# A change to a kernel

A Trainium2 kernel in raw Bass. Each change is traced through the code before it is run; then its result is given, and at the end why.

## The inputs

From the reference program:

~~~python
D_MODEL = 1024
BATCH = 1
SEQ = 256
DEPTH = 1
NORM_EPS = 1e-5
ATT_HEAD_DIM = 128
ATT_HEADS_PER_GROUP = 4
DILATED_GROUPS = ((128, 1), (512, 4), (2048, 16))
N_ATT_GROUPS = len(DILATED_GROUPS)
N_ATT_HEADS = N_ATT_GROUPS * ATT_HEADS_PER_GROUP
ATT_OUT_WIDTH = ATT_HEADS_PER_GROUP * ATT_HEAD_DIM
REL_BUCKETS = 32
REL_MAX_DIST = 2048
RET_HEADS = 4
RET_DK = 128
RET_DV = 256
RET_CHUNK = 128
ROPE_BASE = 10000.0
PROJ_SPLITS = (
    N_ATT_HEADS * ATT_HEAD_DIM, N_ATT_HEADS * ATT_HEAD_DIM, N_ATT_HEADS * ATT_HEAD_DIM,
    RET_HEADS * RET_DK, RET_HEADS * RET_DK,
    RET_HEADS * RET_DV, RET_HEADS * RET_DV,
    D_MODEL, D_MODEL,
)
PROJ_WIDTH = sum(PROJ_SPLITS)
PROJ_OFFSETS = tuple(int(v) for v in np.cumsum(PROJ_SPLITS)[:-1])
N_EXPERTS = 32
TOP_K = 4
D_EXPERT = 1024
SWIGLU_LIMIT = 7.0
SWIGLU_ALPHA = 1.702
MOE_BLOCK = 256
kernel_name = "hybrid_dilated_retention_moe_block"
_drawn_inputs = setup_inputs
def setup_inputs(seed: int = 0) -> dict:
    key = jax.random.key(seed)
    ks = jax.random.split(key, 16)
    D = D_MODEL
    nrm = jax.random.normal
    ret_w = RET_HEADS * RET_DV
    return {
        "x": nrm(ks[0], (BATCH, SEQ, D), jnp.float32),
        "norm_mix_g": 1.0 + 0.02 * nrm(ks[1], (DEPTH, D), jnp.float32),
        "w_in": nrm(ks[2], (DEPTH, D, PROJ_WIDTH), jnp.float32) * D ** -0.5,
        "rel_bias": 0.5 * nrm(ks[3], (REL_BUCKETS, N_ATT_HEADS), jnp.float32),
        "w_att_branch": nrm(ks[4], (DEPTH, ATT_OUT_WIDTH, D), jnp.float32) * ATT_OUT_WIDTH ** -0.5,
        "w_ret_branch": nrm(ks[5], (DEPTH, ret_w, D), jnp.float32) * ret_w ** -0.5,
        "w_out": nrm(ks[6], (DEPTH, D, D), jnp.float32) * D ** -0.5,
        "norm_ffn_g": 1.0 + 0.02 * nrm(ks[7], (DEPTH, D), jnp.float32),
        "w_router": nrm(ks[8], (DEPTH, D, N_EXPERTS), jnp.float32) * D ** -0.5,
        "b_router": 0.01 * nrm(ks[9], (DEPTH, N_EXPERTS), jnp.float32),
        "w1": nrm(ks[10], (DEPTH, N_EXPERTS, D, 2 * D_EXPERT), jnp.float32) * D ** -0.5,
        "b1": 0.01 * nrm(ks[11], (DEPTH, N_EXPERTS, 2 * D_EXPERT), jnp.float32),
        "w2": nrm(ks[12], (DEPTH, N_EXPERTS, D_EXPERT, D), jnp.float32) * D_EXPERT ** -0.5,
        "b2": 0.01 * nrm(ks[13], (DEPTH, N_EXPERTS, D), jnp.float32),
        "norm_final_g": 1.0 + 0.02 * nrm(ks[14], (D,), jnp.float32),
    }
def setup_inputs(seed=0):
    import zlib
    import numpy as np
    out = dict(_drawn_inputs(seed))
    spreads = {}
    factors = {'b1': 8.0, 'b2': 8.0, 'norm_final_g': 2.874}
    for name, (base, spread) in spreads.items():
        noise = np.random.default_rng([zlib.crc32(name.encode()), seed]).standard_normal(out[name].shape)
        drawn = base * np.exp(spread * noise) if base else spread * noise
        out[name] = jnp.asarray(drawn.astype(out[name].dtype))
    for name, factor in factors.items():
        out[name] = (out[name] * factor).astype(out[name].dtype)
    return out
~~~

## The kernel

This version passes the check below. Parts that the changes do not touch are left out, as marked.

~~~python
from contextlib import ExitStack
import numpy as np
import concourse.bass as bass
from concourse import mybir
ALU = mybir.AluOpType
ACT = mybir.ActivationFunctionType
AX = mybir.AxisListType
F32 = mybir.dt.float32
F32R = mybir.dt.float32r
BF16 = mybir.dt.bfloat16
I32 = mybir.dt.int32
U32 = mybir.dt.uint32
P = 128
D = 1024
T = 256
KC = D // P
TT = T // P
EPS = 1e-5
HALF = 512
SLOTS = 4
GROUPS = 3
N_ATT_HEADS = SLOTS * GROUPS
WINDOWS = ((128, 1), (512, 4), (2048, 16))
# ... lines 24 to 29 stand in the diff
TOP_K = 4
F = 1024
CAP = 64
FQ = F // P
# ... lines 34 to 46 left out
BIAS_ROWS = 3 * N_EXP
# ... lines 48 to 58 left out
def host_constants():
    f = np.float32
    p = np.arange(P)
    t = np.arange(T)
    ident = np.eye(P, dtype=f)
    inv = (f(10000.0) ** (-np.arange(0, P, 2, dtype=f) / f(P))).astype(f)
    ang = (t.astype(f)[:, None] * inv[None]).astype(f)
    cos = np.repeat(np.cos(ang).T, 2, axis=0).astype(f)
    sin = np.repeat(np.sin(ang).T, 2, axis=0).astype(f) * np.where(p % 2, f(1.0), f(-1.0))[:, None]
    log_g = np.log(1.0 - 2.0 ** (-5.0 - np.arange(RH)))
    dist = t[None, :] - p[:, None]
    decay = np.where(dist[:, None] >= 0, np.exp(np.maximum(dist, 0)[:, None] * log_g[None, :, None]), 0.0)
    decay = (decay * P ** -0.5).astype(f).reshape(P, RH * T)
    before = (p[:, None] < p[None, :]).astype(f)
    ones = np.ones((P, P), f)
    slot = np.tile(np.arange(1, CAP + 1, dtype=f), (P, 2))
    own = (np.arange(P)[:, None] % N_EXP == np.arange(P)[None, :] % N_EXP).astype(f)
    early = np.concatenate([cos, sin], axis=1)
    lasting = np.concatenate([ident, before, ones, slot, own], axis=1)
    d = 255 - np.arange(384)
    exact = REL_BUCKETS // 2
    large = exact + (np.log(np.maximum(d, 1).astype(f) / f(exact)) / f(np.log(REL_MAX_DIST / exact))
                     * f(REL_BUCKETS - exact)).astype(np.int32)
    bucket = np.where(d < exact, np.maximum(d, 0), np.minimum(large, REL_BUCKETS - 1))
    onehot = (np.arange(REL_BUCKETS)[:, None] == bucket[None]).astype(f)
    mask = np.zeros((N_ATT_HEADS, 384), f)
    for g, (window, dilation) in enumerate(WINDOWS):
# ... lines 86 to 97 stand in the diff
        def sem(name):
            return ctx.enter_context(nc.semaphore(name))
        ps = ctx.enter_context(nc.psum_tensor("ps", [P, 8, HALF], F32))
        psf = ps[:, :, :].rearrange("p b n -> p (b n)")
        def bank(b, n=1):
            return psf[:, b * HALF:(b + n) * HALF]
        w1_ring = sb("w1_ring", [P, KC, 2 * F])
        w1_ring_end = nc.sbuf_base
        w2_ring = sb("w2_ring", [P, FQ, D])
        w1_flat = w1_ring[:, :, :].rearrange("p k n -> p (k n)")
        w2_flat = w2_ring[:, :, :].rearrange("p k n -> p (k n)")
        win = [w1_flat[:, b * KC * HALF:(b + 1) * KC * HALF].rearrange("p (k n) -> p k n", k=KC)
               for b in range(W_BUFS)]
        w_parts = nc.alloc_sbuf_tensor_at("w_parts", [P, UNITS, 2, 2, HALF], F32R, offset=w1_ring_end - 4 * UNITS * 4 * HALF)
        A_W = sb("A_W", [P, 8192])
        hT_at = nc.sbuf_base - 4 * 8192 + 4 * 5120
        A_PT = sb("A_PT", [P, 2304])
        mergedT_hi = nc.alloc_sbuf_tensor_at("mergedT_hi", [P, KC, T], F32R, offset=nc.sbuf_base - 4 * 2048)
        x_parts = nc.alloc_sbuf_tensor_at("x_parts", [P, 3 * TT, D], BF16, offset=nc.sbuf_base - 4 * 2048)
        gr = sb("gr", [P, TT, D])
        mergedT_lo = nc.alloc_sbuf_tensor_at("mergedT_lo", [P, KC, T], F32R, offset=nc.sbuf_base - 4 * TT * D)
        attT_hi = sb("attT_hi", [P, SLOTS, T], F32R)
        xb = sb("xb", [P, TT, D])
        hT_apart = (nc.sbuf_base - 4 * TT * D - hT_at) // 4
        hT_both = nc.alloc_sbuf_tensor_at("hT_both", [P, hT_apart + KC * T], F32R, offset=hT_at)
        hT_hi = hT_both[:, 0:KC * T].rearrange("p (k t) -> p k t", k=KC)
        hT_lo = hT_both[:, hT_apart:hT_apart + KC * T].rearrange("p (k t) -> p k t", k=KC)
        xb_and_att = nc.alloc_sbuf_tensor_at("xb_and_att", [P, 2 * UNIT_WORDS], F32, offset=nc.sbuf_base - 4 * UNIT_WORDS)
        A_ATT = sb("A_ATT", [P, UNIT_WORDS])
        A_QK = sb("A_QK", [P, 2 * UNIT_WORDS])
        retT_hi = nc.alloc_sbuf_tensor_at("retT_hi", [P, KC, T], F32R, offset=nc.sbuf_base - 4 * 8192)
        retT_lo = nc.alloc_sbuf_tensor_at("retT_lo", [P, KC, T], F32R, offset=nc.sbuf_base - 4 * 6144)
        gain = sb("gain", [P, D])
        attT_lo = nc.alloc_sbuf_tensor_at("attT_lo", [P, SLOTS, T], F32R, offset=nc.sbuf_base - 4 * D)
        lasting = sb("lasting", [P, 5 * P])
        before_bf = sb("before_bf", [P, P], BF16)
        ones_bf = sb("ones_bf", [P, P], BF16)
# ... lines 135 to 141 stand in the diff
        bias_sb = sb("bias_sb", [P, 2 * F + D], BF16)
        ident = lasting[:, 0:P]
        slot_ids = lasting[:, 3 * P:4 * P]
        own = lasting[:, 4 * P:5 * P]
# ... lines 146 to 152 left out
        vA = A_W[:, 0:3072].rearrange("p (t n) -> p t n", t=TT)
        vR = A_W[:, 3072:5120].rearrange("p (t n) -> p t n", t=TT)
        wout = A_W[:, 0:8192].rearrange("p (k n) -> p k n", k=KC)
        rel_sb = A_W[0:REL_BUCKETS, 7168:7168 + N_ATT_HEADS]
        onehot_sb = A_W[0:REL_BUCKETS, 7200:7584]
        mask_sb = A_W[0:N_ATT_HEADS, 7584:7968]
# ... lines 159 to 165 left out
        merged = gr[:, :, :].rearrange("p a n -> p (a n)").rearrange("p (h t n) -> p h t n", h=2, t=TT)
        wret = w2_flat.rearrange("p (h k n) -> p h k n", h=2, k=KC)
        xT = [A_W[:, 5120 - 1024 * t:6144 - 1024 * t].rearrange("p (k q) -> p k q", k=KC) for t in range(TT)]
        junk = w2_flat[:, 0:D]
# ... lines 170 to 177 stand in the diff
        gates = route[:, 128:192].rearrange("p (t c) -> p t c", t=TT)
        s_one = route[:, 192:256].bitcast(BF16).rearrange("p (t s) -> p t s", t=TT)
        s_onef = route[:, 256:320]
        sel1 = route[:, 320:320 + CAP // 2].bitcast(BF16)
# ... lines 182 to 189 stand in the diff
        scale_rows = A_W[:, 4608:5120].rearrange("p (k s) -> p k s", k=KC)
        gl = A_W[:, 5120:5632]
        ul = A_W[:, 5632:6144]
        sg = A_W[:, 6144:6656]
# ... lines 194 to 196 left out
        s_w = A_W[:, 6656:6912].rearrange("p (t s) -> p t s", t=TT)
        sc_w = A_W[:, 6912:7168]
        actT = A_W[:, 7168:7680]
        y_sb = A_W[:, 7680:8192]
        last_actT = A_W[:, 0:512]
        last_y = A_W[:, 512:1024]
        last_sc = A_W[:, 1024:1024 + T]
        bias = bias_sb[0:BIAS_ROWS, :]
        bias_f = w2_flat[0:BIAS_ROWS, 4096:7168]
        mask_bf = sb("mask_bf", [P, TT, N_EXP], BF16)
# ... lines 207 to 235 left out
        s_small = sem("router_loaded")
# ... lines 237 to 249 left out
        s_sq = sem("squares_summed")
# ... lines 251 to 288 left out
        s_wo = sem("w_out_done")
        s_x2 = sem("residual_ready")
# ... lines 291 to 295 left out
        s_lg = sem("logits_done")
        s_tk = sem("top_values_ready")
        s_tke = sem("gate_exps_done")
        s_mask = sem("routing_masks_ready")
        s_pos = sem("positions_done")
        s_table = sem("routing_tables_ready")
        s_bload = sem("biases_loaded")
        s_bias = sem("bias_parts_rounded")
        s_rest_b = sem("bias_rests_ready")
        s_fin = sem("final_ready")
# ... lines 306 to 311 stand in the diff
        s_lo = sem("residual_low_parts")
        s_bf = sem("bf16_tables_ready")
        class Steps:
            def __init__(self, name):
# ... lines 316 to 347 left out
        first_units = [A_ATT[:, :], w1_part(0), w1_part(1), A_W[:, 0:UNIT_WORDS]]
        FIRST_PAIR = 26
        def hidden_columns(row, c):
            return row.rearrange("p (g q c j) -> p g c q j", g=2, c=2, j=W2_ROWS)[:, c // 2, c % 2]
# ... lines 352 to 357 left out
        def w1_both(e, u):
            rows = PAIR_ROWS * P
            return w1[bass.ds(e, 1), u // 2 * rows:(u // 2 + 1) * rows, :].rearrange("e (p j) n -> p (e j) n", j=PAIR_ROWS)
        def w2_source(e, u):
            return w2_both(e)[:, u * W2_ROWS:(u + 1) * W2_ROWS, :]
        def w2_both(e):
            return w2[bass.ds(e, 1), :, :].rearrange("e (p j) n -> p (e j) n", j=FQ)
        HALF_UNITS = 3
        OUT_DONE = LAST_BRANCH + KC - 1
        ONE_SHOT = A_W[:, 0:UNIT_WORDS]
# ... lines 368 to 433 left out
        def x_part(part, t):
            return x_parts[:, (0, 1, 2, 4, 3, 5)[2 * part + t], :]
# ... lines 436 to 449 left out
        def _(sp):
# ... lines 451 to 464 left out
            for g in range(1, 17):
                load_win(g)
                if g == 1:
                    sp.dma_start(lasting[:, P:5 * P], c_lasting[:, P:5 * P]).then_inc(s_last, 16)
                    sp.dma_start(rel_sb, rel_bias).then_inc(s_biasin, 16)
                    sp.dma_start(onehot_sb, c_onehot).then_inc(s_biasin, 16)
                    sp.dma_start(mask_sb, c_mask).then_inc(s_biasin, 16)
# ... lines 472 to 479 left out
                if g == 2:
                    for part in range(3):
                        rows = slice(part * N_EXP, (part + 1) * N_EXP)
                        sp.dma_start(bias_f[rows, 0:2 * F], b1).then_inc(s_bload, 16)
                        sp.dma_start(bias_f[rows, 2 * F:2 * F + D], b2).then_inc(s_bload, 16)
# ... lines 485 to 500 left out
            sp.dma_start(wout[:, 5:8, :], w_out[5 * P:D, :].rearrange("(k p) n -> p k n", p=P)).then_inc(s_woutb, 16)
# ... lines 502 to 517 left out
            sp.wait_ge(s_x2, 2 * TT)
# ... lines 519 to 540 left out
            for n, (e, u) in enumerate(((N_EXP - 2, 0), (N_EXP - 2, 1), (N_EXP - 1, 0))):
# ... lines 542 to 550 left out
            sp.wait_ge(s_lo, 2 * TT)
            sp.dma_start(gain[:, :], bass.AP(g_final.tensor, 0, [[0, P], [1, D]])).then_inc(s_gain, 16)
# ... lines 553 to 555 left out
            with sp.If(n > 0):
                with sp.Fori(0, n) as i:
                    sp.wait_ge(s_scattered, i + N_EXP + 1)
                    e = sp.value_load(list_i[0:1, bass.ds(i + 32, 1)], min_val=0, max_val=N_EXP - 1)
# ... lines 560 to 563 left out
            for n, (t, h, cols) in enumerate(HALVES):
# ... lines 565 to 568 left out
        def _(pool):
# ... lines 570 to 573 left out
            pool.tensor_copy(before_bf[:, :], lasting[:, P:2 * P]).then_inc(s_bf, 1)
            pool.wait_ge(s_bload, 96)
            for c in range(3):
                cols = slice(c * D, (c + 1) * D)
                if c:
                    pool.wait_ge(s_bias, 4 * c)
                pool.tensor_copy(bias[:, cols], bias_f[:, cols]).then_inc(s_bias, 1)
                for part in (1, 2):
                    rows = slice(part * N_EXP, (part + 1) * N_EXP)
                    pool.wait_ge(s_bias, 4 * c + part)
                    pool.tensor_tensor(bias_f[rows, cols], bias_f[rows, cols], bias[rows, cols], ALU.subtract)\
                        .then_inc(s_rest_b, 1)
                    pool.wait_ge(s_rest_b, 3 * c + part)
                    pool.tensor_copy(bias[rows, cols], bias_f[rows, cols]).then_inc(s_bias, 1)
                rows = slice(2 * N_EXP, 3 * N_EXP)
                pool.wait_ge(s_bias, 4 * c + 3)
                pool.tensor_tensor(bias_f[rows, cols], bias_f[rows, cols], bias[rows, cols], ALU.subtract)\
                    .then_inc(s_rest_b, 1)
                pool.wait_ge(s_rest_b, 3 * c + 3)
                pool.tensor_copy(bias[rows, cols], bias_f[rows, cols]).then_inc(s_bias, 1)
# ... lines 594 to 600 stand in the diff
                pool.wait_ge(s_mid, m + 1)
                pool.tensor_tensor(x_part(2, t)[:, cols], rest[:, h], x_part(1, t)[:, cols], ALU.subtract)\
# ... lines 603 to 609 stand in the diff
            pool.tensor_tensor(rs_rest, rstd, rs_parts[:, 0, :], ALU.subtract).then_inc(s_rsp, 1)
            pool.wait_ge(s_rsp, 2)
# ... lines 612 to 617 stand in the diff
            rest_part(0)
            rest_part(1)
            low_part(2)
            low_part(3)
# ... lines 622 to 626 left out
        def _(act):
            def store_projection(g):
# ... lines 629 to 637 left out
                elif g < 11:
                    act.activation(vA[:, :, (g - 8) * HALF:(g - 7) * HALF], ps[:, b:b + 2, :], ACT.Copy).then_inc(s_proje, 1)
                elif g < 13:
                    act.activation(vR[:, :, (g - 11) * HALF:(g - 10) * HALF], ps[:, b:b + 2, :], ACT.Copy).then_inc(s_proje, 1)
                elif g < 15:
                    act.activation(gr[:, :, (g - 13) * HALF:(g - 12) * HALF], ps[:, b:b + 2, :], ACT.Silu).then_inc(s_proje, 1)
                else:
                    to = (gateA, gateR)[(g - 15) // 2][:, :, (g - 15) % 2 * HALF:((g - 15) % 2 + 1) * HALF]
# ... lines 646 to 664 left out
            for t in range(TT):
# ... lines 666 to 668 left out
                act.activation(gr[:, 0, :], xb[:, t, :], ACT.Square, accum_out=ssq[:, t:t + 1]).then_inc(s_sq, 1)
            act.wait_ge(s_sq, TT)
            act.activation(rstd, ssq, ACT.Sqrt, bias=eps_col, scale=1.0 / D).then_inc(s_root, 1)
            def high_tokens(b):
                act.wait_ge(s_ht, b + 1)
                act.wait_ge(s_gcol, 1)
                for c in range(2 * b, 2 * b + 2):
                    last = act.activation(hT_hi[:, c, :], ps[:, 4 + b, (c % 2) * T:(c % 2 + 1) * T], ACT.Copy,
                                          scale=gmix_col[:, c:c + 1])
                last.then_inc(s_hte, 1)
# ... lines 679 to 687 left out
            act.activation(xn[:, 1, HALF:D], xb[:, 1, HALF:D], ACT.Copy, scale=rstd[:, 1:2]).then_inc(s_ha, 1)
# ... lines 689 to 693 left out
            high_tokens(3)
            store_and_split(0)
            act.dma_start(decay, c_decay.rearrange("p (h i) -> p h i", h=RH)).then_inc(s_decay, 16)
            act.dma_start(wr_sb[:, :, :].rearrange("p (u j) e -> p u j e", j=PAIR_ROWS),
# ... lines 698 to 704 stand in the diff
            store_and_split(1)
            act.wait_ge(s_tabd, 1)
            act.dma_start(scratch, tab_sb).then_inc(s_tab, 16)
            store_and_split(2)
            act.wait_ge(s_tab, 16)
            act.dma_start(toep, bass.AP(scratch.tensor, 0, [[1, P], [384, N_ATT_HEADS], [1, T]])).then_inc(s_toep, 16)
            for g in range(3, 5):
                store_and_split(g)
            def exps(s):
                act.wait_ge(s_max, s + 1)
                act.activation(probs[:, s % 2, :, 0:P], probs[:, s % 2, :, 0:P], ACT.Exp,
                               bias=negmax[:, 2 * s:2 * s + 1], accum_out=denom[:, 2 * s:2 * s + 1]).then_inc(s_exp, 1)
                act.activation(probs[:, s % 2, :, P:384], probs[:, s % 2, :, P:384], ACT.Exp,
                               bias=negmax[:, 2 * s + 1:2 * s + 2],
                               accum_out=denom[:, 2 * s + 1:2 * s + 2]).then_inc(s_exp, 1)
# ... lines 720 to 773 left out
            for k in range(UNITS, KC):
                high_out(k)
            def high_part(n):
                t, h, cols = HALVES[n]
                act.wait_ge(s_x2, n + 1)
                act.activation(x_part(0, t)[:, cols], x2[:, t, cols], ACT.Copy).then_inc(s_hi, 1)
            def root_mean_square(t):
                act.activation(bank(4, 2), x2[:, t, :], ACT.Square, accum_out=ssq2[:, t:t + 1]).then_inc(s_sq, 1)
                act.wait_ge(s_sq, TT + t + 1)
                act.activation(rstd[:, t:t + 1], ssq2[:, t:t + 1], ACT.Sqrt, bias=eps_col, scale=1.0 / D)\
                    .then_inc(s_root, 1)
            def middle_part(n):
                t, h, cols = HALVES[n]
                act.wait_ge(s_rest, (n + 2) % 4 + 1)
                act.activation(x_part(1, t)[:, cols], rest[:, h], ACT.Copy).then_inc(s_mid, 1)
            act.activation(warm, warm, ACT.Sqrt)
            high_part(0)
            high_part(1)
            for h in range(2):
                act.wait_ge(s_xt, h + 1)
                act.activation(xT[0][:, 4 * h:4 * h + 4, :].rearrange("p k q -> p (k q)"), bank(h), ACT.Copy)\
# ... lines 795 to 810 stand in the diff
                                   ACT.Copy).then_inc(s_res, 1)
            store_residual(0)
            def sigmoid(s, i):
                act.wait_ge(s.g, i + 1)
# ... lines 815 to 842 left out
            for t in range(TT):
                act.wait_ge(*((s_scattered, N_EXP + 1) if t else (s_first, 1)))
                act.activation(junk, bank(4 + 2 * t, 2), ACT.Square, accum_out=ssum[:, t:t + 1]).then_inc(s_sq, 1)
                act.wait_ge(s_sq, 2 * TT + t + 1)
                act.activation(ssum[:, t:t + 1], ssum[:, t:t + 1], ACT.Sqrt, bias=eps_col, scale=1.0 / D)\
                    .then_inc(s_root, 1)
        @block.tensor
        def _(pe):
# ... lines 851 to 854 left out
                        mm = pe.transpose(ps[:, first_bank + c // 2, o:o + P], src[:, t, c * P:(c + 1) * P], ident)
                    if c % 2:
                        mm.then_inc(done, 1)
            def keep_busy(count, n=P):
# ... lines 859 to 865 stand in the diff
            keep_busy(49, 72)
            def transpose_tokens(b):
                for c in range(2 * b, 2 * b + 2):
# ... lines 869 to 875 left out
            keep_busy(4)
            def tokens_both(k):
                row = hT_both[:, k * T:(k + 1) * T]
                return bass.AP(row.tensor, row.offset, [row.ap[0], [hT_apart, 2], [1, T]])
            def project(g, behind_first_row=None):
# ... lines 881 to 887 left out
                for u in range(UNITS):
                    pe.wait_ge(s_wl, UNITS * g + u + 1)
                    for kk in range(2):
                        k = 2 * u + kk
                        first, last = k == 0, k == KC - 1
                        hi, lo = w_parts[:, u, 0, kk, :], w_parts[:, u, 1, kk, :]
                        if g < 8:
                            for c in range(4):
# ... lines 896 to 898 left out
                                mm = pe.matmul(o[:, 0, :], wl, hT_hi[:, k, :], start=False, stop=last,
                                               skip_group_check=True)
                        else:
                            for t in range(TT):
# ... lines 903 to 905 left out
                                mm = pe.matmul(bank(b + t), hl, hi, start=False, stop=last)
# ... lines 907 to 1047 left out
            def add_out(k, t, half):
                mh, ml = mergedT_hi[:, k, t * P:(t + 1) * P], mergedT_lo[:, k, t * P:(t + 1) * P]
                _, wh, wl = wout_views(k)
                cols = slice(half * HALF, (half + 1) * HALF)
# ... lines 1052 to 1055 left out
            def transpose_x2(t):
                for h in range(2):
                    pe.wait_ge(s_x2, 2 * t + h + 1)
                    for c in range(4):
                        k = 4 * h + c
                        mm = pe.transpose(ps[:, 2 * t + h, c * P:(c + 1) * P], row_columns(x2[:, t, :], k), ident)
                    mm.then_inc(s_xt, 1)
            def logits(t, ks):
                for k in ks:
                    rows = wr_sb[:, k, :].rearrange("p (a e) -> p a e", a=1).broadcast_to([P, 4, N_EXP])
                    mm = pe.matmul(ps[:, t, 0:P].rearrange("p (a e) -> p a e", a=4), xT[t][:, k, :], rows,
                                   start=(k == 0), stop=(k == KC - 1))
                return mm
            def fill(b, count):
                for _ in range(count):
                    pe.matmul(ps[:, b, P:2 * P], ones_bf[:, :], ones_bf[:, :], start=True, stop=True)
# ... lines 1072 to 1092 left out
            transpose_x2(1)
            for t, stored in enumerate((s_xte, s_xte1)):
                pe.wait_ge(stored, 1)
                logits(t, range(4))
# ... lines 1097 to 1107 stand in the diff
            def gather_residual(ks):
# ... lines 1109 to 1121 stand in the diff
                        mm = pe.matmul(ps[:, 3, 0:CAP], rs_parts[:, part, t:t + 1].broadcast_to([P, P]), s_one[:, t, :],
                                       start=(part == 0 and t == 0), stop=(part == 2 and t == 1))
                return mm
            def gather(s, i, scaled=False):
# ... lines 1126 to 1128 left out
                for k in range(KC):
                    for part in range(3):
                        for t in range(TT):
                            mm = pe.matmul(ps[:, 2, k * CAP:(k + 1) * CAP], row_columns(x_part(part, t), k),
                                           s_one[:, t, :], start=(part == 0 and t == 0), stop=(part == 2 and t == 1))
# ... lines 1134 to 1140 stand in the diff
                                       s_one[:, 1, :], start=False, stop=(part == 2), skip_group_check=True)
                    if part == 0:
                        pe.wait_ge(s_rsp, 4)
                        for n in range(3):
                            scales = pe.matmul(ps[:, 3, 0:CAP], rs_parts[:, n, 1:2].broadcast_to([P, P]), s_one[:, 1, :],
# ... lines 1146 to 1159 left out
            def hidden_bias(s, i, b=0):
                pe.wait_ge(s.sel1, i + 1)
                for c in range(4):
                    o = ps[CAP * (c % 2):CAP * (c % 2) + CAP, b + c // 2, :]
                    pe.matmul(o, sel1[0:BIAS_ROWS, :], hidden_columns(bias[:, 0:2 * F], c), start=False, stop=False)
            def hidden_first():
                pe.wait_ge(s_xfirst, 1)
                for u in range(W1_UNITS):
# ... lines 1168 to 1171 left out
                    if u == 2:
                        hidden_bias(main, 0, FIRST_BANK)
                        second_scales()
                        pe.wait_ge(s_lo, 2 * TT)
                        gather(main, 1, scaled=True)
            def hidden(i, first, rounds, behind_first_unit):
                pe.wait_ge(main.x, i + 1)
                for u in range(W1_UNITS):
                    flat, landed, count = place(first + u)
                    pe.wait_ge(landed, 2 * rounds + count)
# ... lines 1182 to 1219 left out
            def project_down(i, first, rounds=0):
                down_bias(main, i)
                for u in range(W2_UNITS):
                    flat, landed, count = place(first + u)
                    pe.wait_ge(landed, 2 * rounds + count)
# ... lines 1225 to 1240 left out
            def down_halves(n, e, u, row):
                flat = place(w2_number(e, u))[0]
                for h in range(2):
# ... lines 1244 to 1247 left out
                    for j in range(h * W2_ROWS // 2, (h + 1) * W2_ROWS // 2):
                        mm = row(flat, u * W2_ROWS + j)
                mm.then_inc(s_used, 1)
            def last_row(flat, q):
                for c in range(2):
                    lhs = last_actT[:, (q % 4) * P + (q // 4) * CAP:(q % 4) * P + (q // 4) * CAP + CAP]
                    mm = pe.matmul(ps[CAP * c:CAP * c + CAP, 1, :], lhs,
                                   w2_tile(flat)[:, q % W2_ROWS, c * HALF:(c + 1) * HALF],
                                   start=False, stop=(q == FQ - 1))
                return mm
            def down_last():
# ... lines 1259 to 1271 left out
                for c in range(2):
                    pe.matmul(ps[CAP * c:CAP * c + CAP, 1, :], sel2[0:BIAS_ROWS, :],
                              bias[:, 2 * F + c * HALF:2 * F + (c + 1) * HALF], start=True, stop=False)
# ... lines 1275 to 1301 left out
                pe.wait_ge(main.ye, N_EXP + 1)
                pe.wait_ge(main.swe, N_EXP + 1)
                scatter_tile(0, last_sc, last_y).then_inc(s_first, 1)
                scatter_tile(1, last_sc, last_y).then_inc(s_scattered, 1)
# ... lines 1306 to 1312 stand in the diff
            hidden_first()
            def expert(i, k, rounds):
                def transpose_previous():
# ... lines 1316 to 1342 left out
        def _(dve):
            chain = [0]
            def link(ins):
                chain[0] += 1
                ins.then_inc(s_dve, 1)
                dve.wait_ge(s_dve, chain[0])
            def root_mean_square():
                dve.wait_ge(s_root, 1)
                link(dve.reciprocal(rstd, rstd))
# ... lines 1352 to 1355 left out
            root_mean_square()
            def scale_tokens(t, cols):
                return dve.tensor_scalar(xn[:, t, cols], xb[:, t, cols], rstd[:, t:t + 1], None, ALU.mult)
            def low_tokens(b):
                dve.wait_ge(s_hte, b + 1)
                for c in range(2 * b, 2 * b + 2):
                    last = dve.scalar_tensor_tensor(hT_lo[:, c, :], ps[:, 4 + b, (c % 2) * T:(c % 2 + 1) * T],
                                                    gmix_col[:, c:c + 1], hT_hi[:, c, :].bitcast(F32),
                                                    ALU.mult, ALU.subtract)
                last.then_inc(s_htl, 1)
            for b in range(2):
                for t in range(TT):
                    last = scale_tokens(t, slice(2 * b * P, 2 * (b + 1) * P))
                last.then_inc(s_h, 1)
# ... lines 1370 to 1372 left out
            scale_tokens(0, slice(HALF, D)).then_inc(s_h, 1)
# ... lines 1374 to 1381 left out
            def store_queries_keys(g):
# ... lines 1383 to 1386 left out
                dve.tensor_tensor(query_key_rows(g), sums, query_key_rows(g), ALU.add).then_inc(s_qk, 1)
# ... lines 1388 to 1390 left out
            dve.tensor_tensor(tab_sb, ps[0:N_ATT_HEADS, 2, 0:384], mask_sb, ALU.add).then_inc(s_tabd, 1)
# ... lines 1392 to 1403 left out
            for i in range(2):
                rt4 = swapped[i].rearrange("p (a t) -> p a t", a=4)
                dve.tensor_tensor(rt4, rt4, sin4, ALU.mult).then_inc(s_rotd, 1)
                link(dve.tensor_tensor(qk[:, 6 + i, :, :], qk[:, 6 + i, :, :], cos4, ALU.mult))
                dve.wait_ge(s_rotd, 2 * i + 1)
                dve.tensor_tensor(qk[:, 6 + i, :, :], qk[:, 6 + i, :, :], rt4, ALU.add).then_inc(s_rotd, 1)
# ... lines 1410 to 1414 left out
            def store_scores(s):
# ... lines 1416 to 1424 left out
                dve.tensor_reduce(maxes[:, 2 * s:2 * s + 1], probs[:, b, :, 0:P], AX.XY, ALU.max)
                link(dve.tensor_reduce(maxes[:, 2 * s + 1:2 * s + 2], probs[:, b, :, P:384], AX.XY, ALU.max))
                dve.tensor_scalar(negmax[:, 2 * s:2 * s + 2], maxes[:, 2 * s:2 * s + 2], -1.0, None, ALU.mult)\
                    .then_inc(s_max, 1)
            def softmax_scales(s):
                dve.wait_ge(s_exp, 2 * s + 2)
                link(dve.reciprocal(rden[:, 2 * s:2 * s + 2], denom[:, 2 * s:2 * s + 2]))
                for t, keys in enumerate((slice(0, P), slice(P, 384))):
                    dve.tensor_scalar(probs[:, s % 2, :, keys], probs[:, s % 2, :, keys],
                                      rden[:, 2 * s + t:2 * s + t + 1], None, ALU.mult).then_inc(s_norm, 1)
# ... lines 1435 to 1450 left out
            for h in range(RH):
                dve.wait_ge(s_rs, h + 1)
                dve.tensor_tensor(st[:, h, 0:T], ps[:, 4 + h, 0:T], decay[:, h, :], ALU.mult)
                dve.tensor_tensor(st[:, h, T:384], ps[:, 4 + h, T:384], decay[:, h, 0:P], ALU.mult).then_inc(s_rse, 1)
# ... lines 1455 to 1457 left out
            def ret_head(t, h):
                return psf[:, (4 + 2 * t) * HALF + h * DV:(4 + 2 * t) * HALF + (h + 1) * DV]
            for t in range(TT):
                dve.wait_ge(s_ro, t + 1)
                for h in range(RH):
                    last = dve.bn_stats(bns[:, 4 * t + h, :], ret_head(t, h))
            link(last)
            for n in range(8):
                last = dve.bn_aggr(mv[:, n, :], bns[:, n, :])
            link(last)
            dve.tensor_scalar(rrstd, mv[:, :, 1], EPS, None, ALU.add).then_inc(s_rv, 1)
# ... lines 1469 to 1471 left out
            link(dve.reciprocal(rrstd, rrstd))
            dve.wait_ge(s_proje, 7)
            for t in range(TT):
                for h in range(RH):
                    n = 4 * t + h
                    last = dve.tensor_scalar(gr[:, t, h * DV:(h + 1) * DV], gr[:, t, h * DV:(h + 1) * DV],
                                             rrstd[:, n:n + 1], None, ALU.mult)
                link(last)
                for h in range(RH):
                    n = 4 * t + h
                    last = dve.scalar_tensor_tensor(gr[:, t, h * DV:(h + 1) * DV], ret_head(t, h), mv[:, n, 0:1],
                                                    gr[:, t, h * DV:(h + 1) * DV], ALU.subtract, ALU.mult)
                last.then_inc(s_rg, 1)
                for u in range(2):
# ... lines 1486 to 1492 stand in the diff
                raw, hi, lo = branch_views(r)
                dve.wait_ge(s_wh, LAST_UNIT + r + 1)
                dve.tensor_tensor(lo, raw, hi.bitcast(F32), ALU.subtract).then_inc(s_wl, 1)
# ... lines 1496 to 1499 left out
            def gate_att(h, b):
                cols = slice(h * HALF, (h + 1) * HALF)
                dve.wait_ge(s_proje, 9)
                dve.wait_ge(s_wu, BRANCH_DONE[2 * h])
                dve.tensor_tensor(gateA[:, :, cols], gateA[:, :, cols], ps[:, b:b + TT, :], ALU.mult).then_inc(s_atg, 1)
            def merge(h, b):
                cols = slice(h * HALF, (h + 1) * HALF)
                dve.wait_ge(s_proje, 11)
                dve.wait_ge(s_wu, BRANCH_DONE[2 * h + 1])
                link(dve.tensor_tensor(gateR[:, :, cols], gateR[:, :, cols], ps[:, b:b + TT, :], ALU.mult))
                dve.wait_ge(s_atg, h + 1)
                dve.tensor_tensor(merged[:, h], gateA[:, :, cols], gateR[:, :, cols], ALU.add).then_inc(s_mg, 1)
# ... lines 1512 to 1543 left out
            def residual(t):
                dve.wait_ge(s_x[t], 32)
                for h in range(2):
                    dve.wait_ge(s_wo, t * (h + 1) + 1)
                    cols = slice(h * HALF, (h + 1) * HALF)
                    dve.tensor_tensor(in_row_pairs(x2[:, t, cols])[:, 0], by_row_pair(xb[:, t, cols])[:, 0],
                                      by_row_pair(bank(4 + 2 * t + h))[:, 0], ALU.add).then_inc(s_x2, 1)
            def residual_scale(t):
                dve.wait_ge(s_root, t + 2)
                dve.reciprocal(rstd[:, t:t + 1], rstd[:, t:t + 1]).then_inc(s_r2, 1)
                dve.wait_ge(s_r2, t + 1)
            residual(0)
            residual(1)
# ... lines 1557 to 1573 stand in the diff
                link(dve.scalar_tensor_tensor(posm[:, t, 0:N_EXP], ps[:, t, 256:288], 1.0, mask_bf[:, t, :],
                                              ALU.add, ALU.mult))
            dve.wait_ge(s_bf, 1)
            residual_scale(0)
            choose_experts(0)
            positions(0)
            dve.tensor_scalar(s_onef, slot_ids[:, 0:CAP], posm[:, 0, 0:1], None, ALU.is_equal).then_inc(s_slots0, 1)
# ... lines 1581 to 1583 left out
            dve.tensor_scalar(s_one[:, 1, :], slot_ids[:, 0:CAP], posm[:, 1, 0:1], None, ALU.is_equal)\
                .then_inc(main.slots, 1)
            def slots(s, i, col):
                for t in range(TT):
                    last = dve.tensor_scalar(s_one[:, t, :], slot_ids[:, 0:CAP], posm[:, t, bass.ds(col, 1)], None,
                                             ALU.is_equal)
                last.then_inc(s.slots, 1)
            def choose_bias(tile, done, col):
                dve.tensor_scalar(tile[0:BIAS_ROWS, :], lasting[0:BIAS_ROWS, 2 * P:2 * P + CAP],
                                  own[0:BIAS_ROWS, bass.ds(col, 1)], None, ALU.mult).then_inc(done, 1)
            gain_of_row = g_col[:, :].rearrange("p (k a) -> p k a", a=1).broadcast_to([P, KC, CAP])
            def store_scales(s, i, scale):
                dve.wait_ge(s.gathered, i * 2 + 1)
                rows = ps[:, 3, 0:CAP].rearrange("p (a s) -> p a s", a=1).broadcast_to([P, KC, CAP])
                dve.tensor_tensor(scale, rows, gain_of_row, ALU.mult).then_inc(s.scales, 1)
            def store_x(s, i, scale):
                dve.wait_ge(s.scales, i + 1)
                dve.wait_ge(s.gathered, i * 2 + 2)
                dve.tensor_tensor(XT, bank(2).rearrange("p (k s) -> p k s", k=KC), scale, ALU.mult).then_inc(s.x, 1)
            dve.tensor_scalar(lists[0:1, 96:128], ps[0:1, 1, 288:320], 0.0, None, ALU.add)
            dve.wait_ge(main.gathered, 1)
            scale_row = ps[:, 3, 0:CAP].rearrange("p (a s) -> p a s", a=1)
            for n, rows in enumerate((slice(0, W1_ROWS), slice(W1_ROWS, KC))):
                count = rows.stop - rows.start
                scaled = dve.tensor_tensor(scale_rows[:, rows, :], scale_row.broadcast_to([P, count, CAP]),
                                           gain_of_row[:, rows, :], ALU.mult)
# ... lines 1610 to 1612 left out
                else:
                    link(scaled)
                    dve.wait_ge(main.gathered, 2)
                dve.tensor_tensor(XT_first[:, rows, :], bank(2).rearrange("p (k s) -> p k s", k=KC)[:, rows, :],
                                  scale_rows[:, rows, :], ALU.mult).then_inc(main.x if n else s_xfirst, 1)
            choose_bias(sel1, main.sel1, 0)
            choose_bias(sel2, main.sel2, 0)
            for b in range(1, 4):
                last = dve.tensor_scalar(posm[:, :, b * N_EXP:(b + 1) * N_EXP], posm[:, :, 0:N_EXP], -1.0 * b * CAP,
                                         None, ALU.add)
            link(last)
# ... lines 1624 to 1636 stand in the diff
            link(last)
            link(dve.tensor_reduce(lists[0:1, 64:65], keys, AX.X, ALU.add))
            link(dve.tensor_copy(list_i[0:1, 0:1], lists[0:1, 64:65]))
            link(dve.tensor_tensor(keys, keys, item_sb[:, :], ALU.mult))
            link(dve.max(lists[0:1, 64:72], keys))
            link(dve.match_replace(keys, lists[0:1, 64:72], keys, 0.0))
            link(dve.max(lists[0:1, 72:80], keys))
            link(dve.tensor_scalar(lists[0:1, 64:80], lists[0:1, 64:80], -1.0, float(P), ALU.mult, ALU.add))
            link(dve.tensor_scalar(lists[0:1, 64:80], lists[0:1, 64:80], float(P - 1), None, ALU.min))
            dve.tensor_copy(list_i[0:1, 16:32], lists[0:1, 64:80])
            for b in range(1, 4):
                last = dve.tensor_scalar(lists[0:1, 80:96] if b == 1 else lists[0:1, 96 + 16 * (b - 2):112 + 16 * (b - 2)],
                                         lists[0:1, 64:80], float(b * N_EXP), -float(N_EXP), ALU.is_ge, ALU.mult)
            link(last)
            for b in range(3):
                link(dve.tensor_tensor(lists[0:1, 64:80], lists[0:1, 64:80], lists[0:1, 80 + 16 * b:96 + 16 * b], ALU.add))
            dve.tensor_copy(list_i[0:1, 32:48], lists[0:1, 64:80]).then_inc(s_table, 1)
            dve.wait_ge(s_table, 1)
            def gated_slots(s, i, col, e):
                for t in range(TT):
                    last = dve.tensor_scalar(s_w[:, t, :], slot_ids, posm[:, t, bass.ds(col, 1)],
                                             gates[:, t, bass.ds(e, 1)], ALU.is_equal, ALU.mult)
                last.then_inc(s.wslots, 1)
# ... lines 1660 to 1663 left out
            def activate(s, i, stored=None, b=0):
# ... lines 1665 to 1673 left out
                dve.scalar_tensor_tensor(ul, ul, 1.0, gl, ALU.add, ALU.mult).then_inc(s.chain, 1)
                dve.wait_ge(s.chain, i * 2 + 2)
                dve.wait_ge(s.sig, i + 1)
                dve.tensor_tensor(act_sb.rearrange("s (j p) -> s j p", j=W2_ROWS),
                                  ul.rearrange("s (p j) -> s j p", j=W2_ROWS),
                                  sg.rearrange("s (p j) -> s j p", j=W2_ROWS), ALU.mult).then_inc(s.act, 1)
# ... lines 1680 to 1716 left out
            with dve.If(n > 0):
# ... lines 1718 to 1720 left out
                with dve.Fori(0, n) as i:
                    item = dve.value_load(list_i[0:1, bass.ds(i + 16, 1)], min_val=0, max_val=P - 1)
# ... lines 1723 to 1736 left out
            for n, (t, h, cols) in enumerate(HALVES):
# ... lines 1738 to 1740 left out
                dve.scalar_tensor_tensor(xb[:, t, cols], bank(4 + 2 * t + h), ssum[:, t:t + 1], gain[:, cols],
                                         ALU.mult, ALU.mult).then_inc(s_fin, 1)
# ... lines 1743 to 1753 left out
        args.append(nc.dram_tensor(name, a.shape, _mybir.dt.from_np(a.dtype), kind="ExternalInput").ap())
# ... lines 1755 to 1765 left out
~~~

## The check

Each version is built for the chip and then run in the instruction-level simulator with its race detector on. The run must end, and the outputs must be finite and agree with the reference within bounds. A version can fail by a data race, a semaphore race, a deadlock, NaN or inf, wrong values, a read of memory that it has not written, or a refusal by the build. The simulator fills memory that was never written with NaN and refuses most reads of bytes that still belong to an earlier tile.

## Change 1, to the kernel above

~~~diff
--- before.py
+++ after.py
@@ -24,6 +24,7 @@
 ATT_SCALE = 128.0 ** -0.5
 REL_BUCKETS, REL_MAX_DIST = 32, 2048
 MASKED = -1.0e30
+NO_LOGIT = 3.0e38
 RH = 4
 DV = 256
 N_EXP = 32
@@ -86,12 +87,11 @@
         seen = (d >= 0) & (d % dilation == 0) & (d <= window)
         mask[g * SLOTS:(g + 1) * SLOTS] = np.where(seen, 0.0, MASKED)
     item = np.tile((P - np.arange(P, dtype=f)), (1, 1))
-    e_of = np.tile(np.arange(N_EXP, dtype=f), (P, 1))
     return {"c_early": early, "c_lasting": lasting, "c_decay": decay, "c_onehot": onehot,
-            "c_mask": mask, "c_item": item, "c_expert": e_of}
+            "c_mask": mask, "c_item": item}
 def hybrid_block_kernel(nc, x_in, g_mix, w_in, rel_bias, w_att, w_ret, w_out, g_ffn, w_router, b_router,
                         w1, b1, w2, b2, g_final, c_early, c_lasting, c_decay, c_onehot, c_mask, c_item,
-                        c_expert, out):
+                        out):
     with ExitStack() as ctx:
         def sb(name, shape, dt=F32):
             return ctx.enter_context(nc.sbuf_tensor(name, shape, dt))
@@ -135,7 +135,6 @@
         wr_sb = sb("wr_sb", [P, KC, N_EXP])
         br_sb = sb("br_sb", [P, N_EXP])
         item_sb = sb("item_sb", [1, P])
-        expert_sb = sb("expert_sb", [P, N_EXP])
         g_col = sb("g_col", [P, KC])
         g_rows = sb("g_rows", [KC, P])
         small = sb("small", [P, 192])
@@ -170,8 +169,8 @@
         rest = gain[:, :].rearrange("p (h d) -> p h d", h=2)
         x2 = A_W[:, 6144:8192].rearrange("p (t d) -> p t d", t=TT)
         route = sb("route", [P, 384])
-        chosen = lasting[:, P:2 * P].bitcast(BF16).rearrange("p (t j e) -> p t j e", t=TT, j=TOP_K)
-        weighed = A_W[:, 5632:5888].rearrange("p (t j e) -> p t j e", t=TT, j=TOP_K)
+        powers = A_W[:, 5632:5696].rearrange("p (t e) -> p t e", t=TT)
+        emptied = A_W[:, 5696:5760].rearrange("p (t e) -> p t e", t=TT)
         keys = A_W[0:1, 5888:6016]
         posm = A_PT[:, 0:256].rearrange("p (t c) -> p t c", t=TT)
         top = route[:, 0:128]
@@ -182,8 +181,6 @@
         sel2 = route[:, 320 + CAP // 2:320 + CAP].bitcast(BF16)
         lists = wr_sb[0:1, 0:4, :].rearrange("p k e -> p (k e)")
         list_i = lists.bitcast(I32)
-        ids = top[:, 16:32].rearrange("p (t j) -> p t j", t=TT)
-        gexp = top[:, 96:104].rearrange("p (t j) -> p t j", t=TT)
         gden = top[:, 104:106]
         lowest = top[:, 106:108].rearrange("p (t j) -> p t j", t=TT)
         XT = A_W[:, 4096:4608].rearrange("p (k s) -> p k s", k=KC)
@@ -306,6 +303,7 @@
         s_scattered = sem("scattered")
         s_wr = sem("router_scaled")
         s_hi = sem("residual_high_parts")
+        s_hi_last = sem("last_residual_high_part")
         s_rest = sem("residual_rests_ready")
         s_mid = sem("residual_middle_parts")
         s_xte1 = sem("second_tile_x_transposed_stored")
@@ -594,7 +592,7 @@
             pool.wait_ge(s_bias, 12)
             def rest_part(n):
                 t, h, cols = HALVES[n]
-                pool.wait_ge(s_hi, n + 1)
+                pool.wait_ge(*((s_hi_last, 1) if n == 3 else (s_hi, n + 1)))
                 pool.tensor_tensor(rest[:, h], x2[:, t, cols], x_part(0, t)[:, cols], ALU.subtract).then_inc(s_rest, 1)
             def low_part(m):
                 t, h, cols = HALVES[(2, 3, 0, 1)[m]]
@@ -603,7 +601,6 @@
                     .then_inc(s_lo, 1)
             rest_part(2)
             rest_part(3)
-            low_part(0)
             pool.wait_ge(s_r2, TT)
             pool.tensor_copy(rs_parts[:, 0, :], rstd).then_inc(s_rsp, 1)
             pool.wait_ge(s_rsp, 1)
@@ -612,6 +609,7 @@
             pool.tensor_copy(rs_parts[:, 1, :], rs_rest).then_inc(s_rsp, 1)
             pool.wait_ge(s_rsp, 3)
             pool.tensor_tensor(rs_parts[:, 2, :], rs_rest, rs_parts[:, 1, :], ALU.subtract).then_inc(s_rsp, 1)
+            low_part(0)
             low_part(1)
             pool.wait_ge(main.x, 1)
             pool.wait_ge(s_lo, TT)
@@ -698,7 +696,6 @@
                           w_router.rearrange("(u p j) e -> p u j e", p=P, j=PAIR_ROWS)).then_inc(s_small, 16)
             act.dma_start(br_sb[:, :], bass.AP(b_router.tensor, 0, [[0, P], [1, N_EXP]])).then_inc(s_small, 16)
             act.dma_start(item_sb[:, :], c_item).then_inc(s_small, 16)
-            act.dma_start(expert_sb[:, :], c_expert).then_inc(s_small, 16)
             with nc.allow_non_contiguous_dma(reason="1024 words, off the critical path"):
                 act.dma_start(g_col[:, :].rearrange("p (u j) -> p u j", j=PAIR_ROWS),
                               g_ffn.rearrange("(u p j) -> p u j", p=P, j=PAIR_ROWS)).then_inc(s_small, 16)
@@ -795,16 +792,15 @@
                     .then_inc(s_xte, 1)
             high_part(2)
             root_mean_square(0)
-            high_part(3)
+            root_mean_square(1)
             middle_part(2)
-            root_mean_square(1)
             middle_part(3)
             middle_part(0)
             middle_part(1)
             act.wait_ge(s_tk, 1)
             for t in range(TT):
-                act.activation(gexp[:, t, :], top[:, 8 * t:8 * t + 4], ACT.Exp, bias=lowest[:, t, :],
-                               accum_out=gden[:, t:t + 1]).then_inc(s_tke, 1)
+                act.activation(powers[:, t, :], top[:, 32 + t * 32:64 + t * 32], ACT.Exp, bias=lowest[:, t, :])\
+                    .then_inc(s_tke, 1)
             def store_residual(t):
                 for h in range(2):
                     act.activation(by_row_pair(bank(4 + 2 * t + h))[:, 0], in_row_pairs(x2[:, t, h * HALF:(h + 1) * HALF])[:, 0],
@@ -859,7 +855,7 @@
                 for _ in range(count):
                     pe.matmul(ps[:, 1, 0:n], ones_bf[:, :], ones_bf[:, 0:n], start=True, stop=True)
             pe.wait_ge(s_const, 1)
-            keep_busy(81, 72)
+            keep_busy(91, 64)
             pe.wait_ge(s_ident, 16)
             pe.wait_ge(s_grows, 16)
             pe.transpose(ps[:, 3, 0:KC], g_rows[:, :], ident[0:KC, 0:KC]).then_inc(s_gt, 1)
@@ -1097,11 +1093,10 @@
                 pe.wait_ge(stored, 2)
                 if t == 0:
                     logits(0, range(4, KC)).then_inc(s_lg, 1)
-            logits(1, range(4, 7))
+            logits(1, range(4, 5))
             pe.wait_ge(s_mask, 1)
             pe.matmul(ps[:, 0, 256:288], before_bf[:, :], mask_bf[:, 0, :], start=True, stop=True).then_inc(s_pos, 1)
-            logits(1, range(7, KC)).then_inc(s_lg, 1)
-            fill(2, 6)
+            logits(1, range(5, KC)).then_inc(s_lg, 1)
             pe.wait_ge(s_slots0, 1)
             pe.matmul(ps[:, 3, 0:CAP], rstd[:, 0:1].broadcast_to([P, P]), s_onef, start=True, stop=False,
                       skip_group_check=True)
@@ -1109,13 +1104,13 @@
                 for k in ks:
                     pe.matmul(ps[:, 2, k * CAP:(k + 1) * CAP], row_columns(x2[:, 0, :], k), s_onef, start=(k == 0),
                               stop=False, skip_group_check=True)
-            gather_residual(range(6))
+            gather_residual(range(4))
             pe.wait_ge(s_mask, TT)
             pe.matmul(ps[:, 1, 256:288], before_bf[:, :], mask_bf[:, 1, :], start=True, stop=False)
             pe.matmul(ps[:, 1, 256:288], ones_bf[:, :], mask_bf[:, 0, :], start=False, stop=True)
             pe.matmul(ps[:, 1, 288:320], ones_bf[:, :], mask_bf[:, 0, :], start=True, stop=False)
             pe.matmul(ps[:, 1, 288:320], ones_bf[:, :], mask_bf[:, 1, :], start=False, stop=True).then_inc(s_pos, 1)
-            gather_residual(range(6, KC))
+            gather_residual(range(4, KC))
             def gather_scales():
                 for part in range(3):
                     for t in range(TT):
@@ -1134,7 +1129,8 @@
                 mm.then_inc(s.gathered, 1)
             def gather_first():
                 pe.wait_ge(main.slots, 1)
-                for part, (ready, count) in enumerate(((s_hi, 2 * TT), (s_mid, 2), (s_lo, 2))):
+                pe.wait_ge(s_hi_last, 1)
+                for part, (ready, count) in enumerate(((s_hi, 2 * TT - 1), (s_mid, 2), (s_lo, 2))):
                     pe.wait_ge(ready, count)
                     for k in range(KC):
                         mm = pe.matmul(ps[:, 2, k * CAP:(k + 1) * CAP], row_columns(x_part(part, 1), k),
@@ -1306,7 +1302,7 @@
             def second_scales():
                 pe.wait_ge(main.slots, 2)
                 gather_scales().then_inc(main.gathered, 1)
-            fill(0, 6)
+            fill(0, 2)
             gather_first()
             fill(0, 6)
             pe.wait_ge(s_bias, 12)
@@ -1486,7 +1482,8 @@
                     low(16 * UNITS + 2 + 2 * t + u)
             for u in range(17 * UNITS + 2, LAST_UNIT):
                 low(u)
-            dve.wait_ge(s_small, 80)
+            link(dve.memset(top[:, 108:120], NO_LOGIT))
+            dve.wait_ge(s_small, 64)
             for k in range(KC):
                 dve.tensor_scalar(wr_sb[:, k, :], wr_sb[:, k, :], g_col[:, k:k + 1], None, ALU.mult).then_inc(s_wr, 1)
             def low_branch(r):
@@ -1557,17 +1554,18 @@
             for h in range(2):
                 dve.wait_ge(s_xt, h + 3)
                 dve.tensor_copy(xT[1][:, 4 * h:4 * h + 4, :].rearrange("p k q -> p (k q)"), bank(2 + h)).then_inc(s_xte1, 1)
+            dve.wait_ge(s_x2, 2 * TT)
+            dve.tensor_copy(x_part(0, 1)[:, HALF:D], x2[:, 1, HALF:D]).then_inc(s_hi_last, 1)
             lg = [top[:, 32 + t * 32:64 + t * 32] for t in range(TT)]
             best = top[:, 0:16].rearrange("p (t j) -> p t j", t=TT)
             def choose_experts(t):
                 dve.wait_ge(s_lg, t + 1)
                 link(dve.scalar_tensor_tensor(lg[t], ps[:, t, 0:N_EXP], rstd[:, t:t + 1], br_sb[:, :], ALU.mult, ALU.add))
                 link(dve.max(best[:, t, :], lg[t]))
-                link(dve.max_index(ids[:, t, :].bitcast(U32), best[:, t, :], lg[t]))
-                experts = expert_sb[:, :].rearrange("p (a e) -> p a e", a=1).broadcast_to([P, TOP_K, N_EXP])
-                owners = ids[:, t, 0:TOP_K].bitcast(U32).rearrange("p (j a) -> p j a", a=1).broadcast_to([P, TOP_K, N_EXP])
-                link(dve.tensor_tensor(chosen[:, t], experts, owners, ALU.is_equal))
-                dve.tensor_reduce(mask_bf[:, t, :], chosen[:, t].rearrange("p j e -> p e j"), AX.X, ALU.max).then_inc(s_mask, 1)
+                row = top[:, 8 * t:8 * t + TOP_K]
+                wanted = bass.AP(row.tensor, row.offset, [row.ap[0], [108, 2], [1, TOP_K]])
+                link(dve.match_replace(emptied[:, t, :], wanted, lg[t], -NO_LOGIT))
+                dve.tensor_tensor(mask_bf[:, t, :], emptied[:, t, :], lg[t], ALU.not_equal).then_inc(s_mask, 1)
             def positions(t):
                 dve.wait_ge(s_mask, t + 1)
                 dve.wait_ge(s_pos, t + 1)
@@ -1624,13 +1622,12 @@
             slots(main, 1, 1)
             dve.tensor_scalar(lowest, best[:, :, 0:1], -1.0, None, ALU.mult).then_inc(s_tk, 1)
             dve.wait_ge(s_tke, TT)
+            link(dve.tensor_tensor(powers, powers, mask_bf[:, :, :], ALU.mult))
+            link(dve.tensor_reduce(gden, powers, AX.X, ALU.add))
             link(dve.reciprocal(gden, gden))
             for t in range(TT):
-                last = dve.tensor_scalar(gexp[:, t, :], gexp[:, t, :], gden[:, t:t + 1], None, ALU.mult)
+                last = dve.tensor_scalar(gates[:, t, :], powers[:, t, :], gden[:, t:t + 1], None, ALU.mult)
             link(last)
-            shares = gexp.rearrange("p t (j a) -> p t j a", a=1).broadcast_to([P, TT, TOP_K, N_EXP])
-            link(dve.tensor_tensor(weighed, chosen, shares, ALU.mult))
-            link(dve.tensor_reduce(gates, weighed.rearrange("p t j e -> p t e j"), AX.X, ALU.add))
             for b in range(4):
                 last = dve.tensor_scalar(keys[:, b * N_EXP:(b + 1) * N_EXP], lists[0:1, 96:128],
                                          float(b * CAP) if b else 1.0e9, None, ALU.is_gt)
~~~

### Trace

1. The diff in order:
 - `NO_LOGIT` is added. `c_expert` and `expert_sb` go.
 - `chosen` and `weighed` become `powers` (A_W 5632:5696) and `emptied` (A_W 5696:5760). `ids` and `gexp` go.
 - New semaphore `s_hi_last`. `rest_part(3)` waits on it.
 - Pool: `low_part(0)` moves behind the `rs_parts` work.
 - ACT: one DMA on `s_small` goes. `high_part(3)` goes and `root_mean_square(1)` moves before `middle_part(2)`. The Exp now covers all 32 logits.
 - PE: `keep_busy` and `fill` counts change, the `logits(1)` split moves to 5, `gather_residual` splits at 4, and `gather_first` waits on `s_hi_last` and `s_hi` 3.
 - DVE: memset of `top[:, 108:120]`, `s_small` wait 64, copy of the last high part, `match_replace` with `not_equal` for the mask, and gates from masked powers.

2. `s_small`. Remaining increments: `wr_sb`, `br_sb`, `item_sb`, `g_col`, four times 16 = 64. The old total was 80 with five DMAs. The new wait is the full count.

3. Do the new A_W views collide with live data? `xT[0]` is A_W 5120:6144, so `powers` and `emptied` both lie in it; `xT[1]` is 4096:5120. `emptied[:, 0]` is written in `choose_experts(0)` after `dve.wait_ge(s_lg, 1)`, and that increment sits on the last matmul of `logits(0, range(4, KC))`. The Trainium skill says matmuls complete in program order, so every read of `xT[0]` has ended. `powers` is written by ACT after `s_tk`, which DVE raises later still. `ul` (5632:6144) is written later by DVE, after `link(last)` on the gates. `keys` starts at 5888. No overlap with live bytes.

4. The `match_replace` operand. For t=0 `row` starts at column 0, and step 108 adds 108..111. For t=1 it starts at 8 and adds 116..119. The memset covers 108..119, so all eight values are written. `gden` (104:106) and `lowest` (106:108) stay clear. 3.0e38 fits fp32 and matches no logit; the four best become -3.0e38, and `not_equal` gives 1 exactly there. The memset is linked, and each producer inside `choose_experts` is linked before its reader.

5. Gates. Exp of `lg - best` over 32 columns is at most 1. The mask multiply, the sum over e, the reciprocal and the scale give the same softmax over four experts. `s_tke` is raised once per tile, TT = 2 in all, and DVE waits for 2 before reading `powers`. The values agree with the old form.

6. `s_hi` counting. ACT now raises it for n = 0, 1, 2, so it ends at 3. `rest_part(2)` waits 3; `rest_part(3)` waits `s_hi_last` 1; `gather_first` waits 3 and `s_hi_last` 1. The DVE copy writes `x_part(0, 1)[:, HALF:D]` after `dve.wait_ge(s_x2, 2 * TT)`, the condition that `high_part(3)` had. Every printed reader of that half has an order.

7. Pool order. `low_part(0)` now comes after `pool.wait_ge(s_r2, TT)` and the `rs_parts` chain. Can that form a cycle? `s_r2` = 2 needs DVE's second `residual_scale`, which needs `s_root` 3 from `root_mean_square(1)` on ACT. That is now ahead of all the middle parts, so it does not depend on `s_rest`. `gather_first` on PE waits `s_lo` 2, which comes after. `middle_part(0)` waits `s_rest` 3, which Pool gives after `main.x`; `s_tk` comes after that on DVE. The printed waits show no cycle.

8. The removed ACT line carried a wait. `high_part(3)` ran `act.wait_ge(s_x2, n + 1)`, that is `s_x2 >= 4`. Its old successor, after `middle_part(2)`, was `root_mean_square(1)`, whose first line is `act.activation(bank(4, 2), x2[:, t, :], ACT.Square, accum_out=ssq2[:, t:t + 1])`, with no wait in front of it inside the function. Does anything else give ACT `s_x2 >= 4` before it?
 - DVE: `residual(0)` raises `s_x2` to 1 and 2; `residual(1)` to 3 for x2[:, 1, 0:512] and to 4 for x2[:, 1, 512:1024].
 - ACT: `high_part(0)` waits 1, `high_part(1)` waits 2, the two copies of `xT[0]` wait `s_xt` 1 and 2, `high_part(2)` waits 3. Then come `root_mean_square(0)` and `root_mean_square(1)`.
 - `s_xt` 1 and 2 come from `transpose_x2(0)`, which waits `s_x2` 1 and 2; that leads back to `residual(0)` only.
 - The wait in `root_mean_square(0)` is `s_sq` 3, raised by ACT itself, as `s_root` is.
 So ACT knows at most `s_x2 >= 3` when it reads all 1024 columns of `x2[:, 1, :]`.

9. Could the ordering come in another way? `s_x2` = 3 is the completion of the h=0 add of tile 1; the h=1 add is issued after it, behind its own `s_wo` wait of `1 * 2 + 1 = 3`. Completion of the earlier add says nothing about the later one. ACT and DVE are separate engines, which the Trainium skill says meet only through semaphores. The ACT stretch from `high_part(0)` to the Exp stands printed in full, so no unseen line there holds the wait. The write of x2[:, 1, 512:1024] by DVE and its read by ACT are unordered. On a typical schedule the Square over tile 0 gives DVE time to finish, so the numbers may still be right, but time is no order.

10. Remaining places. `root_mean_square(1)` writes banks 4 and 5, which `residual(0)` has read by `s_x2` 2; `residual(1)` reads banks 6 and 7, so the missing wait adds no bank conflict. On PE, `logits(1, range(4, 5))` keeps start at k=0 and stop at k=7; `gather_residual(range(4))` contains k=0, so the `start` that clears bank 2 still comes first, and dropping `fill(2, 6)` loses nothing that is read.

11. Weighing. Routing, counts, overlaps and queue order hold in the printed lines. The missing `s_x2 >= 4` ahead of ACT's Square over tile 1 is there on every schedule as an absent ordering, whereas a wrong value needs unlucky timing. The race detector is expected to report a read of `x2` on ACT against the DVE add.

Verdict before the run: it fails with a data race (chance of passing: 7 in 100).

### Result

The version failed with a data race.

~~~text
RaceCondition: Single-core race (core 0)
READ(A_W) without proper synchronization with prior op WRITE(A_W) which is DVE instruction #234, but this READ is only synchronized with DVE instructions through #233.
Prior Instruction I-5195 : DVE TensorTensor wait:S[w_out_done]>=3 out=[dt.float32@A_W_set+7680:[[8192, 128], [1, 512]]] in=[dt.float32@xb_set+1536:[[2048, 128], [2, 2], [4, 128], [1, 2]], dt.float32@ps_set+3584:[[4096, 128], [2, 2], [4, 128], [1, 2]]] op=AluOpType.add  update:S[residual_ready]++1
Current Instruction I-982 : ACT Activation out=[dt.float32@ps_set+2048:[[4096, 128], [1, 1024]], dt.float32@small_set+113:[[192, 128], [1, 1]]] in=[dt.float32@A_W_set+7168:[[8192, 128], [1, 1024]], 0, 1, 0] func=ActivationFunctionType.Square  update:S[squares_summed]++1
~~~

## Trying a fix

Steps 8 and 9 found this: `I-982` is the Square in `root_mean_square(1)`, reading `A_W` from 7168 over 1024 columns, and `I-5195`, DVE #234, is the add writing from 7680 behind `w_out_done` 3. ACT is ordered only through #233, so it needs `s_x2` 4.

~~~diff
--- before.py
+++ after.py
@@ -793,4 +793,5 @@
             high_part(2)
             root_mean_square(0)
+            act.wait_ge(s_x2, 2 * TT)
             root_mean_square(1)
             middle_part(2)
~~~

The wait orders the Square over tile 1 after all four residual adds and changes no count. It needs only DVE's `residual(1)`, which waits for PE's output matmuls and the loaded input; the old `high_part(3)` held the same wait at the same place on the ACT path, behind `root_mean_square(0)`, so a cycle is unlikely. The main risk is a fault hidden behind this one, in the two-piece `match_replace` operand or in left-out lines. Chance of passing: 86 in 100.

The patched version passed the check.

The run confirms that the added wait closes the reported race and that no further fault showed in the simulator; the patched version was not run on a chip. The patch cures the fault with no more order than needed: it gives up only an overlap of the Square over tile 1 with the h=1 add, which was never allowed. Every part of the change stays.

## Why change 1 failed

The deciding rule comes from the Trainium skill's page on the architecture: engines run in parallel and only a semaphore orders them, so a reader on another engine must be ordered, by its own wait or through a chain of waits, after every write that it reads. Before the change, `act.wait_ge(s_x2, n + 1)` in `high_part(3)` gave that order to the Square behind it. A chip is exposed too: that page calls unsynced concurrent access a real hazard, and a stale half row would spoil `ssq2` and `rstd`.

The trace in hindsight. The forecast before the first run was right. Step 8 decided it, and it holds: it named the wait that left with `high_part(3)`, listed those that remain, and found ACT holding at most `s_x2 >= 3`. Step 9 holds too and excluded another path.

The passing run of the patched version supports what steps 2 to 7 concluded: the `s_small` total of 64, the overlap with `xT[0]`, the strided `match_replace` operand, the masked gates, `s_hi` at 3, and the Pool order. It supports them for the simulator only. The worry in the try about a hidden fault in the two-piece `match_replace` operand did not come true.

To carry over. When an instruction with a wait is removed or moved to another engine, list the later reads and writes that relied on that wait, and check that each is still ordered, by another wait or a chain of them, after the accesses that it must follow. Here the whole-row Square needed the count 4 and kept only 3.
